# A change to a kernel

A Trainium2 kernel in Tile. Each change is traced through the code before it is run; then its result is given, and at the end why.

## The inputs

From the reference program:

~~~python
D_MODEL = 1024
BATCH = 1
SEQ = 1024
DEPTH = 2
D_MIX = D_MODEL
DN_HEADS = 4
DN_DK = 128
DN_DV = 128
DN_CONV = 4
DN_CHUNK = 64
DN_WIDTH = DN_HEADS * DN_DV
DN_KEY_WIDTH = DN_HEADS * DN_DK
GLA_HEADS = 4
GLA_DK = 64
GLA_DV = 128
GLA_GATE_RANK = 16
GLA_TAU = 16.0
GLA_CHUNK = 16
GLA_WIDTH = GLA_HEADS * GLA_DV
GLA_KEY_WIDTH = GLA_HEADS * GLA_DK
IN_SIZES = (DN_KEY_WIDTH, DN_KEY_WIDTH, DN_WIDTH,
            DN_WIDTH,
            DN_HEADS, DN_HEADS,
            GLA_KEY_WIDTH, GLA_KEY_WIDTH, GLA_WIDTH,
            GLA_WIDTH,
            GLA_GATE_RANK)
D_IN_PROJ = 3 * 512 + 512 + 4 + 4 + 256 + 256 + 512 + 512 + 16
DEEPNORM_ALPHA = (2.0 * DEPTH) ** 0.25
DEEPNORM_BETA = (8.0 * DEPTH) ** -0.25
NORM_EPS = 1e-6
GRID_W = 64
N_HEADS = 16
HEAD_DIM = D_MODEL // N_HEADS
NA_ROWS = 8
NA_COLS = 16
NA_QCOLS = NA_COLS
NA_KCOLS = 2 * NA_COLS
GQA_KV_HEADS = 4
GQA_GROUP = N_HEADS // GQA_KV_HEADS
Q_BLOCK = 128
ROPE_THETA = 10000.0
N_GROUPS = 4
TOP_K = 2
def setup_inputs(seed=0):
    out = dict(first_inputs(seed))
    for name, value in second_inputs(seed + 1).items():
        if name != "x":
            out[name + "_2"] = value
    return out
def setup_inputs(seed=0):
    import zlib
    import numpy as np
    out = dict(_drawn_inputs(seed))
    spreads = {}
    factors = {'gla_gate_b': 3.873,
     'dn_norm_g': 7.421,
     'gla_norm_g': 6.919,
     'ada_b_2': 4.082,
     'na_rpb_2': 8.0,
     'gqa_q_norm_2': 33.707,
     'gqa_k_norm_2': 28.215,
     'moe_b_group_2': 8.0,
     'moe_b_expert_2': 6.409}
    for name, (base, spread) in spreads.items():
        noise = np.random.default_rng([zlib.crc32(name.encode()), seed]).standard_normal(out[name].shape)
        drawn = base * np.exp(spread * noise) if base else spread * noise
        out[name] = __import__('jax').numpy.asarray(drawn.astype(out[name].dtype))
    for name, factor in factors.items():
        out[name] = (out[name] * factor).astype(out[name].dtype)
    return out
~~~

## The kernel

This version passes the check below. Parts that the changes do not touch are left out, as marked.

~~~python
import math
from contextlib import ExitStack, contextmanager
import numpy as np
import concourse.bass as bass
import concourse.tile as tile
from concourse import mybir
F32 = mybir.dt.float32
F32R = mybir.dt.float32r
BF16 = mybir.dt.bfloat16
I32 = mybir.dt.int32
U8 = mybir.dt.uint8
AF = mybir.ActivationFunctionType
ALU = mybir.AluOpType
AX = mybir.AxisListType
PSUM = bass.MemoryType.PSUM
DRAM = bass.MemoryType.DRAM
S = 1024
D = 1024
NT = 8
# ... lines 20 to 82 left out
class Flow:
# ... lines 84 to 91 left out
        self.wrote, self.read = {}, {}
# ... lines 93 to 121 left out
    def last(self, ap):
        return max((d[p][0] for p in parts(ap) for d in (self.wrote, self.read) if p in d), default=0.0)
# ... lines 124 to 140 left out
    def dma(self, out, in_, after=None):
        i = self.nc.sync.dma_start(out, in_)
        if after is not None:
            info = mybir.DependencyInfo(mybir.DependencyClass.Sync, mybir.DependencyReason.DATA)
            self.tc.add_manual_dep(i.ins, after.ins.name, info, reason="order")
        n = int(np.prod([int(s) for s in out.shape])) * 4
        start = max(self.clock["DMA"], self.ready("DMA", [out], [in_]))
        self.clock["DMA"] = start + n / 360e3
        end = self.clock["DMA"] + 2.0
        self.mark("DMA", end, [out], [in_])
        return end
    @contextmanager
    def aside(self):
        t = self.cur.time
        yield
        self.cur.time = t
    def set(self, ev, value=None, t=None):
        ev.t, ev.value = (self.cur.time if t is None else t), value
    def spawn(self, gen, prio):
        c = Chain(gen, prio)
        c.time = self.cur.time
        self.chains.append(c)
        self.chains.sort(key=lambda c: c.prio)
        return c.done
# ... lines 165 to 169 left out
    def until(self, t):
        if t > self.cur.time:
            self.cur.time = t
            yield
# ... lines 174 to 208 left out
    def rows(self, j=128):
# ... lines 210 to 254 left out
    def give(self, *bufs):
        for b in bufs:
            if b.user is not None:
                b.user.held -= b.n
            for j in range(b.n):
                self.free[b.i + j] = self.flow.last(b.ap)
def several(arena, n, user=None, dt=F32):
    bufs = []
    for _ in range(n):
        bufs.append((yield from arena.take(user, dt=dt)))
    return bufs
# ... lines 266 to 272 left out
    return bass.AP(tensor=vec.tensor, offset=vec.offset + off, ap=[[0, 128], [1, n]])
# ... lines 274 to 277 left out
    after = (i[:, None] > i[None, :]).astype(np.float32)
# ... lines 279 to 294 left out
def setup(ctx, tc, I):
    K = Ctx()
    K.tc, K.nc, K.I = tc, tc.nc, I
    nc = K.nc
    K.const = ctx.enter_context(tc.tile_pool(name="const", bufs=1))
    arena = ctx.enter_context(tc.tile_pool(name="arena", bufs=1))
    ps = ctx.enter_context(tc.tile_pool(name="ps", bufs=1, space=PSUM))
    K.dram = ctx.enter_context(tc.tile_pool(name="dram", bufs=1, space=DRAM))
    K.F = F = Flow(tc)
    K.A = Arena(F, N_SLOTS, lambda i, n, dt: arena.tile([128, 1024], dt, name="slot", tag=f"slot{i}"), fresh=True)
    small = arena.tile([128, N_SMALL * 32], F32, name="small")
    K.small = Arena(F, N_SMALL, lambda i, n, dt: small[:, i * 32:(i + n) * 32])
    bank_ = ps.tile([128, 8 * 512], F32, name="banks")
    K.banks = Arena(F, 8, lambda i, n, dt: bank_[:, i * 512:(i + n) * 512])
    c = K.const.tile([128, 3 * 128 + 2], F32, name="c32")
    nc.sync.dma_start(c, I["k_f32"])
    K.ident, K.upto, K.after, K.heads = c[:, 0:128], c[:, 128:256], c[:, 256:384], c[:, 384:386]
    K.ones = K.const.tile([128, 128], F32, name="ones")
# ... lines 313 to 319 left out
    V = K.F.vector
    b = sm(K, 2 * n)
    w, t = b.f[:, 0:n].bitcast(I32), b.f[:, n:2 * n]
    V.tensor_scalar(w, x.bitcast(I32), 1, None, op0=ALU.logical_shift_right)
# ... lines 324 to 326 left out
    for _ in range(3):
# ... lines 328 to 335 left out
def split(K, hi, lo, src, scale=None, pool=False):
    F = K.F
    if scale is None:
        F.scalar.activation(hi, src, AF.Copy)
        (F.gpsimd if pool else F.vector).tensor_sub(lo, src, hi.bitcast(F32))
    else:
        F.scalar.activation(hi, src, AF.Copy, scale=scale)
        F.vector.scalar_tensor_tensor(lo, src, scale, hi.bitcast(F32), op0=ALU.mult, op1=ALU.subtract)
class Weights:
    def __init__(self, K):
        self.K, self.queue, self.raw, self.ready, self.limit, self.out = K, [], [], [], 3, 0
        self.user = K.A.user(-1, 0)
    def ask(self, srcs, shape, scale=None):
        self.queue.append((srcs, shape, scale))
    def load(self):
        K = self.K
# ... lines 352 to 361 left out
    def split(self):
        K = self.K
        while True:
            if not self.raw:
                yield lambda: self.raw
            b, scale, t = self.raw[0]
            yield from K.F.until(t)
            w = yield from several(K.A, 2, self.user, F32R)
            split(K, w[0].r, w[1].r, b.f, scale)
            K.A.give(b)
            e = Event()
            K.F.set(e, w)
            self.raw.pop(0)
            self.ready.append(e)
# ... lines 376 to 385 left out
def ask_cols(K, w, col, scale=None):
# ... lines 387 to 390 left out
        self.K = K
# ... lines 392 to 399 left out
        for _ in range(KD):
# ... lines 401 to 408 left out
    def give(self):
        self.K.A.give(*self.hi, *self.lo)
        self.K.F.set(self.free)
# ... lines 412 to 428 left out
def turn(K, dst, src, cols=None):
    F = K.F
    ps, n = [], src.shape[0]
# ... lines 432 to 446 left out
def fill_xt(K, X, x, t, cols=None, pool=False):
    F = K.F
# ... lines 449 to 473 left out
    F = K.F
# ... lines 475 to 486 left out
def affine(K, g, b, out, ready, mod=None, n=0):
    V = K.F.vector
# ... lines 489 to 501 left out
    nc, I, F = K.nc, K.I, K.F
    P = Ctx()
    if l == 0:
        K.dnm = K.const.tile([128, 128], BF16, name="dnm")
        K.eye16 = K.const.tile([64, 256], BF16, name="eye16")
        K.glm = K.const.tile([128, 5, 128], U8, name="glm")
        K.upto_r = K.const.tile([128, 128], F32R, name="upto_r")
# ... lines 509 to 515 left out
        K.solve_d = [[K.dram.tile([NT * PITCH], F32, name=f"solve{n}{i}") for i in "lt"] for n in range(2)]
# ... lines 517 to 533 left out
        F.vector.tensor_scalar(t, t, 0.5, None, op0=ALU.mult)
# ... lines 535 to 547 left out
    F = K.F
    F.vector.scalar_tensor_tensor(out_ln, x, -1.0, x, op0=ALU.mult, op1=ALU.min)
    F.scalar.activation(out_ln, out_ln, AF.Exp)
    F.scalar.activation(out_ln, out_ln, AF.Ln, bias=1.0)
# ... lines 552 to 561 left out
    F, T, V = K.F, K.F.tensor, K.F.vector
# ... lines 563 to 583 left out
    V.tensor_scalar(P.beta, P.beta, 1.0, None, op0=ALU.add)
# ... lines 585 to 588 left out
    V.scalar_tensor_tensor(t, y, 0.0, t, op0=ALU.max, op1=ALU.add)
# ... lines 590 to 621 left out
        V.scalar_tensor_tensor(lf, lf, 0.0, ls.f, op0=ALU.min, op1=ALU.subtract)
# ... lines 623 to 627 left out
    F, V = K.F, K.F.vector
# ... lines 629 to 653 left out
def proj(K, X, user, ev, gate=False, scale=1.0):
    F = K.F
# ... lines 656 to 686 left out
    def __init__(self, oT, k, late=False):
        self.oT, self.k, self.late, self.done = oT, k, late, Event()
    def put(self, K, z, user):
        F = K.F
# ... lines 691 to 701 left out
def head_out(K, o, ss, z, gain, dst, user, by=None):
    F, V = K.F, K.F.vector
# ... lines 704 to 715 left out
        V.scalar_tensor_tensor(zs, p.f, gain, zs, op0=ALU.mult, op1=ALU.mult)
# ... lines 717 to 722 left out
    return bass.AP(tensor=d.tensor, offset=d.offset + c0 * PITCH, ap=[[128, 128], [PITCH, n], [1, 128]])
def blocks_of(d, c0, n):
    return bass.AP(tensor=d.tensor, offset=d.offset + c0 * PITCH, ap=[[PITCH // 8, 8 * n], [128, 16], [1, 16]])
def solve(K, H, b, kT, g2, sL, D, L, W):
    F, T, V = K.F, K.F.tensor, K.F.vector
    cs = slice(4 * b, 4 * b + 4)
    cols = slice(512 * b, 512 * b + 512)
    D, L = D.rows()[:, cs], L.rows()[:, cs]
# ... lines 731 to 745 left out
    ps = slice(32 * b, 32 * b + 32)
# ... lines 747 to 750 left out
    M, TL, TT, Q = (x.rows()[:, cs] for x in H.work)
# ... lines 752 to 804 left out
    F, V = K.F, K.F.vector
# ... lines 806 to 821 left out
    F, V = K.F, K.F.vector
    sq = yield from K.A.take(user)
    F.gpsimd.tensor_mul(sq.f, x.f, x.f)
    V.tensor_reduce(ss, sq.rows(), axis=AX.X, op=ALU.add)
# ... lines 826 to 828 left out
def delta_head(K, P, l, h, evs, user, prio, dst):
    F, T, V = K.F, K.F.tensor, K.F.vector
    A = K.A
# ... lines 832 to 834 left out
        g2.append((yield from A.take(user, dt=F32R)))
# ... lines 836 to 849 left out
    for _ in range(3):
        work.append((yield from A.take(user)))
    D, L, W = work
    H = Ctx()
# ... lines 854 to 893 left out
    M, TL, TT, Q = H.work
# ... lines 895 to 915 left out
    for c in range(NT):
# ... lines 917 to 941 left out
        with F.aside():
            T.matmul(poa, at.rows()[:, c], vn.f, start=True, stop=True)
            oc = o.rows()[:, c]
            if c:
                F.scalar.activation(oc, poq, AF.Copy, scale=P.eG[:, h, c:c + 1])
                V.tensor_add(oc, poa, oc)
            else:
                F.scalar.activation(oc, poa, AF.Copy)
# ... lines 950 to 964 left out
    F, V = K.F, K.F.vector
# ... lines 966 to 986 left out
def gla_pair(K, P, l, pr, evs, user, prio, dsts):
    F, T, V, A = K.F, K.F.tensor, K.F.vector, K.A
    yield P.gl_ready
    B = yield from A.take(user)
    for g in range(2):
# ... lines 992 to 996 left out
        F.scalar.activation(B.f[:, g * 512:g * 512 + 512], p.f, AF.Copy)
# ... lines 998 to 1006 left out
    for i in range(2):
        at.append((yield from A.take(user)))
        with F.aside():
# ... lines 1010 to 1022 left out
    F.spawn(levels(), prio - 0.1)
    for n in range(6, 0, -1):
# ... lines 1025 to 1029 left out
        if n > 4:
# ... lines 1031 to 1041 left out
            with F.aside():
                for i in range(2):
                    for m, s in enumerate(starts):
# ... lines 1045 to 1047 left out
                        else:
                            F.scalar.activation(at[i].rows()[s:s + h, :, s + h:s + 2 * h], pv[o:o + h], AF.Copy)
                K.banks.give(p)
        else:
            for g in range(2):
                for i in range(2):
# ... lines 1054 to 1059 left out
                    with F.aside():
# ... lines 1061 to 1077 left out
    with F.aside():
# ... lines 1079 to 1091 left out
    with F.aside():
# ... lines 1093 to 1104 left out
    for c in range(NT):
# ... lines 1106 to 1117 left out
        with F.aside():
            for i in range(2):
# ... lines 1120 to 1126 left out
                F.scalar.activation(o[i].rows()[:, c], pof, AF.Copy)
# ... lines 1128 to 1139 left out
def hybrid_layer(K, l, P, X, outs, prio):
    F = K.F
# ... lines 1142 to 1146 left out
    for kind, i in (("d", 0), ("d", 1), ("g", 0), ("d", 2), ("d", 3), ("g", 1)):
        u = K.A.user(prio + n, DN_PEAK if kind == "d" else GLA_PEAK)
        if kind == "d":
# ... lines 1150 to 1152 left out
            work = [conv_silu(K, P, X, 4 + i, u, evs["k"]), conv_silu(K, P, X, i, u, evs["q"]),
                    conv_silu(K, P, X, 8 + i, u, evs["v"]), proj(K, X, u, evs["z"], gate=True)]
            done.append(F.spawn(delta_head(K, P, l, i, evs, u, prio + n, outs[i]), prio + n))
        else:
# ... lines 1157 to 1164 left out
            work += [proj(K, X, u, evs[f"z{j}"], gate=True) for j in range(2)]
            done.append(F.spawn(gla_pair(K, P, l, i, evs, u, prio + n, outs[4 + 2 * i:6 + 2 * i]), prio + n))
# ... lines 1167 to 1175 left out
    F.spawn(feed(), prio + 50)
# ... lines 1177 to 1184 left out
def load_wout(K, w, X, user, out, X2, gain=None):
    yield X.free
    raws, gn = [], None
    if gain is not None:
        gn, t = yield from load_rows(K, user, gain)
        yield from K.F.until(t)
        K.F.scalar.activation(gn.f, gn.f, AF.Identity, bias=K.ones[:, 0:1])
    for k in range(KD):
        b = yield from K.A.take(user)
        raws.append((b, K.F.dma(b.f, w[k * 128:(k + 1) * 128, :])))
        if k:
            yield from split_wout(K, raws[k - 1], user, out, gn)
    yield from split_wout(K, raws[-1], user, out, gn)
    if gn is not None:
        K.A.give(gn)
    if X2 is not None:
        X2.user.peak = 2 * KD
def split_wout(K, raw, user, out, gn):
    b, t = raw
    w = yield from several(K.A, 2, user, F32R)
    yield from K.F.until(t)
    with K.F.aside():
        if gn is not None:
            K.F.vector.tensor_mul(b.f, b.f, gn.f)
        split(K, w[0].r, w[1].r, b.f)
        K.A.give(b)
    out.append(w)
def normalise(K, x, eps, src=None, mid=None):
    F, V = K.F, K.F.vector
# ... lines 1214 to 1220 left out
    if mid is not None:
        mid()
# ... lines 1223 to 1225 left out
    F.scalar.activation(x, src, AF.Identity, bias=r[:, 2:3], scale=r[:, 1:2])
    if mid is not None:
        return s, r[:, 1:2], r[:, 2:3]
    K.small.give(s)
# ... lines 1230 to 1236 stand in the diff
        for v in (self.g, self.b):
            r, t = yield from load_rows(K, user, v)
            yield from K.F.until(t)
            K.F.scalar.activation(r.f, r.f, AF.Copy, scale=ALPHA)
            self.rows.append(r)
        if self.mod is not None:
# ... lines 1243 to 1246 left out
            yield from K.F.until(t)
# ... lines 1248 to 1253 left out
    def affine(self, K, x, fast=0):
        P, V = K.F.gpsimd, K.F.vector
        (V if fast > 1 else P).tensor_mul(x.f, x.f, self.rows[0].f)
        (V if fast > 0 else P).tensor_add(x.f, x.f, self.rows[1].f)
    def put(self, K, x, t, user):
        V = K.F.vector
        if self.mod is not None:
            h = yield from K.A.take(user)
            with K.F.aside():
                V.tensor_mul(h.f, x.f, self.rows[2].f)
# ... lines 1264 to 1269 stand in the diff
            K.F.dma(self.x[t * 128:(t + 1) * 128, :], x.f)
    def tile(self, K, x, t):
        F = K.F
        e = F.dma(x.f, self.x[t * 128:(t + 1) * 128, :])
        yield from F.until(e)
        if self.rows:
            self.affine(K, x)
        elif not self.early:
            F.scalar.activation(x.f, x.f, AF.Copy, scale=ALPHA)
    def leave(self, K):
        K.A.give(*self.rows)
        self.rows = []
def out_proj_ln(K, oT, outs, wout, rows, eps, after, post, user, prio, freed=None):
    F, T, V, A = K.F, K.F.tensor, K.F.vector, K.A
    early, late = [o for o in outs if not o.late], [o for o in outs if o.late]
# ... lines 1285 to 1288 left out
    def load():
        for o in early:
            yield o.done
        for t in range(NT):
# ... lines 1293 to 1299 left out
            yield from F.until(tr)
            w = yield from several(A, 2, user, F32R)
            split(K, w[0].r[:, :ne * 128], w[1].r[:, :ne * 128], raw.f[:, :ne * 128])
# ... lines 1303 to 1307 left out
    F.spawn(load(), prio - 0.5)
# ... lines 1309 to 1325 left out
    def one(t, hi, lo, x, there):
        ps = []
        cut = slice(t * 128, (t + 1) * 128)
        for n in range(2):
            p = yield from K.banks.take()
            ps.append(p)
# ... lines 1332 to 1337 left out
        for o in late:
# ... lines 1339 to 1341 left out
        for n in range(2):
            p, s = ps[n], slice(n * 512, n * 512 + 512)
            for o in late:
# ... lines 1345 to 1347 left out
            with F.aside():
                V.tensor_add(x.f[:, s], x.f[:, s], p.f)
                K.banks.give(p)
                if n:
                    posts.append(F.spawn(finish(t, x), prio - 0.4 + 0.01 * t))
            yield
        A.give(hi, lo)
    for t in range(NT):
# ... lines 1356 to 1360 left out
        tiles.append(F.spawn(one(t, *ins.pop(0).value), prio + 0.01 * t))
    for e in tiles:
        yield e
# ... lines 1364 to 1370 stand in the diff
        yield e
    rows.leave(K)
    after.leave(K)
def first_xt(K, X, x_dram):
    F = K.F
# ... lines 1376 to 1380 left out
    for t in range(NT):
        yield from F.until(xs[t][1])
        yield from fill_xt(K, X, xs[t][0].f, t)
        K.A.give(xs[t][0])
class Next:
    def __init__(self, K, name, order, g, b, mod=None):
        self.K, self.X, self.pool = K, XT(K), False
        self.X.user = K.A.user(order, 0)
        self.cols, self.ready = K.const.tile([128, 16], F32, name=name), Event()
        K.F.spawn(affine(K, g, b, self.cols, self.ready, mod), order)
# ... lines 1391 to 1396 left out
def first_block(K, x_dram, x_bufs):
    F, I = K.F, K.I
    K.W = Weights(K)
    F.spawn(K.W.load(), -2)
    F.spawn(K.W.split(), -1)
    P = [hybrid_params(K, l) for l in range(2)]
    X = XT(K)
    F.spawn(first_xt(K, X, x_dram), 0)
    rows = Rows(x_dram)
    for l in range(2):
# ... lines 1407 to 1410 left out
        F.spawn(hybrid_layer(K, l, P[l], X, outs, prio), prio)
# ... lines 1412 to 1414 left out
        F.spawn(load_wout(K, I["w_out"][l], X, user, wout, N.X), prio + 60)
        yield X.free
        after = Rows(x_bufs[l], g, b)
        yield from out_proj_ln(K, oT, outs, wout, rows, 1e-6, after, N.post, user, prio + 70)
        rows, X = after, N.X
# ... lines 1420 to 1455 left out
    nc, I = K.nc, K.I
    K.iota = K.const.tile([128, 204], F32, name="iota")
    nc.sync.dma_start(K.iota, I["k_iota"])
    K.ones_b = K.const.tile([128, 128], BF16, name="ones_b")
    nc.vector.memset(K.ones_b, 1.0)
    K.before_b = K.const.tile([128, 128], BF16, name="before_b")
    nc.vector.tensor_sub(K.before_b, K.upto, K.ident)
    K.both = K.const.tile([128, NT, 32], BF16, name="both")
    K.cact = K.const.tile([128, 8], F32, name="c_act")
    K.mod_d = [K.dram.tile([6 * D], F32, name=f"mod{i}") for i in range(2)]
    K.modT = [K.const.tile([128, 48], F32, name=f"modT{i}") for i in range(2)]
    K.mod_ready, K.attending = [Event(), Event()], Event()
PACE = (3, 3)
PEAK, LOADS, FROM = 2, 1, 0
def modulation(K, order):
    I, F, T = K.I, K.F, K.F.tensor
# ... lines 1472 to 1474 left out
    yield from F.until(t)
# ... lines 1476 to 1496 left out
    F.spawn(load(), 144)
    for l in range(2):
        raw = K.dram.tile([6 * D], F32, name=f"modr{l}")
        t = 0
        for g in range(3):
            p = None
            for h in range(2):
                total = None
                for k in range(KD):
# ... lines 1506 to 1508 left out
                    yield from F.until(t)
                    if total is None:
                        F.scalar.activation(b.f, b.f, AF.Copy, scale=K.cact[:, k:k + 1])
# ... lines 1512 to 1516 left out
                    yield from F.until(F.clock["DVE"] + PACE[l])
# ... lines 1518 to 1531 left out
        yield from F.until(t)
        F.dma(ab.f[:48], I["ada_b_2"][l].rearrange("(r c) -> r c", c=128))
        t = F.dma(m.f[:48], raw.rearrange("(r c) -> r c", c=128))
        yield from F.until(t)
# ... lines 1536 to 1549 left out
def na_feed(K, X, pr, G, user):
    F, V, A, I = K.F, K.F.vector, K.A, K.I
    lo, up = slice(0, 64), slice(64, 128)
    w = yield from K.W.next()
    G.Q = yield from several(A, 2, user, F32R)
    Qv = [q.r.rearrange("p (b r c) -> p r b c", b=4, c=16) for q in G.Q]
    Qf = [q.f.rearrange("p (b r c) -> p r b c", b=4, c=16) for q in G.Q]
    for h in range(2):
# ... lines 1558 to 1560 left out
        with F.aside():
            F.scalar.activation(Qv[0][lo, s], pv[lo], AF.Copy)
            F.scalar.activation(Qv[1][up, s], pv[up], AF.Copy)
# ... lines 1564 to 1568 left out
    G.KH = yield from several(A, 2, user, F32R)
    G.KL = yield from several(A, 2, user, F32R)
    for h in range(2):
        s = slice(h * 512, h * 512 + 512)
        p = yield from gemm_cols(K, X, w, h)
        with F.aside():
            for o in (lo, up):
                F.scalar.activation(G.KH[0].r[o, s], p.f[lo], AF.Copy)
                F.scalar.activation(G.KH[1].r[o, s], p.f[up], AF.Copy)
# ... lines 1578 to 1583 left out
    vb = yield from several(A, 2, user)
    for h in range(2):
        p = yield from gemm_cols(K, X, w, h)
        pv = grid(p.f)
        with F.aside():
            for b in range(4):
# ... lines 1590 to 1593 left out
                else:
                    F.scalar.activation(d, s, AF.Copy)
# ... lines 1596 to 1598 left out
    yield from F.until(t)
    G.V = vb
# ... lines 1601 to 1608 left out
def na_tile(K, G, mask, f, b, po, user):
    F, T, V = K.F, K.F.tensor, K.F.vector
# ... lines 1611 to 1614 left out
    with F.aside():
# ... lines 1616 to 1622 left out
    ps = []
    for i in range(2):
# ... lines 1625 to 1628 left out
        ps.append(p)
    for i in range(2):
        sc, m = w[i], mm.f[:, 3 * i:3 * i + 3]
        V.tensor_tensor_reduce(out=sc, in0=ps[i].f[:, :384], in1=sc, scale=-1.0, scalar=BIG, op0=ALU.add, op1=ALU.min,
                               accum_out=m[:, 0:1])
        K.banks.give(ps[i])
        F.scalar.activation(sc, sc, AF.Exp, scale=-1.0, bias=m[:, 0:1], accum_out=m[:, 1:2])
# ... lines 1636 to 1640 left out
    for i in range(2):
# ... lines 1642 to 1647 left out
        else:
            F.scalar.activation(w[i], p.f[:, :384], AF.Copy)
# ... lines 1650 to 1658 left out
def na_mixer(K, X, outs, prio):
    F, A, I = K.F, K.A, K.I
    W = I["na_w_qkv_2"][0]
    base = A.user(prio, 6)
    K.W.limit = 4
# ... lines 1664 to 1673 left out
    for pr in range(8):
        G = Ctx()
# ... lines 1676 to 1685 left out
    for pr, (G, user) in enumerate(groups):
# ... lines 1687 to 1701 left out
        last = G
# ... lines 1703 to 1719 left out
    F, V = K.F, K.F.vector
# ... lines 1721 to 1725 left out
        V.tensor_scalar(g.f, g.f, scale, None, op0=ALU.mult)
# ... lines 1727 to 1737 left out
def gemm_rows(K, X, ws, t):
# ... lines 1739 to 1743 left out
    for k in range(KD):
        hi, lo = (a.rrows(256)[:, k % 4] for a in ws[k // 4])
        xh, xl = X.hi[k].r[:, s], X.lo[k].r[:, s]
# ... lines 1747 to 1752 left out
def normed(K, X, ws, tab, user, out):
    F, V, A = K.F, K.F.vector, K.A
    T = tab.f.rearrange("p (t n c) -> p t n c", n=4, c=32)
    halves = []
# ... lines 1757 to 1776 left out
    F, V = K.F, K.F.vector
# ... lines 1778 to 1803 left out
def gqa_tile(K, Q, KH, KL, q0, P):
    F, T, V = K.F, K.F.tensor, K.F.vector
# ... lines 1806 to 1812 left out
    F.scalar.activation(P, p.f, AF.Exp, bias=mm.f[:, 0:1], accum_out=mm.f[:, 1:2])
    K.banks.give(p)
    V.reciprocal(mm.f[:, 2:3], mm.f[:, 1:2])
    F.scalar.activation(P, P, AF.Copy, scale=mm.f[:, 2:3])
    K.small.give(mm)
    Pv = P.rearrange("p (c j) -> p c j", j=128)
    for n in range(2):
# ... lines 1820 to 1824 left out
        else:
            F.scalar.activation(Pv[:, 0:4], p.rows(), AF.Copy)
        K.banks.give(p)
def gqa_close(K, tiles, PT, runs, Vb, c, oS, q, dst, Q):
    F, T = K.F, K.F.tensor
# ... lines 1830 to 1847 left out
def gqa_mixer(K, X, outs, prio, l=0):
    F, V, A, I = K.F, K.F.vector, K.A, K.I
# ... lines 1850 to 1853 left out
    K.W.limit = 4
# ... lines 1855 to 1860 left out
    yield from F.until(t)
# ... lines 1862 to 1864 left out
    KH = yield from several(A, 4, base, F32R)
    KL = yield from several(A, 4, base, F32R)
    Vb = yield from several(K.A, 2, base)
    half = lambda i: slice(64 * i, 64 * i + 64)
    k_ready, heads = Event(), []
    def k_out(pair, h, p):
        s = slice(h * 512, h * 512 + 512)
        yield
        for i in range(2):
            for o in range(2):
                F.scalar.activation(KH[2 * pair + i].r[half(o), s], p.f[half(i)], AF.Copy)
            for o in range(2):
                V.tensor_sub(KL[2 * pair + i].r[half(o), s], p.f[half(i)], KH[2 * pair + i].f[half(i), s])
    def values(ws):
        for t in range(NT):
            p = yield from gemm_rows(K, X, ws, t)
            with F.aside():
                F.scalar.activation(Vb[t // 4].rows(256)[:, t % 4], p.f[:, :256], AF.Copy)
# ... lines 1883 to 1885 left out
    def feed():
        ws = [(yield from K.W.next()), (yield from K.W.next())]
        wv = [(yield from K.W.next()), (yield from K.W.next())]
        K.W.limit = 2
        v = F.spawn(values(wv), prio + 51)
# ... lines 1891 to 1894 left out
        for c in range(4):
            Q = []
            hs, ls = half(0), half(1)
            def q_out(pair, h, p, Q=Q):
                s = slice(h * 512, h * 512 + 512)
                for i in range(2):
# ... lines 1901 to 1903 left out
                    F.scalar.activation(q.r[hs, s], p.f[half(i)], AF.Copy)
# ... lines 1905 to 1912 left out
    fed = F.spawn(feed(), prio + 50)
# ... lines 1914 to 1916 left out
    for _ in range(4):
        runs.append((0.0, (yield from several(A, 2, att))))
    own = [b for _, r in runs for b in r]
    open_, n, closed = [], 0, []
    for c in range(4):
# ... lines 1922 to 1925 left out
        for pr in range(2):
            Q = heads[c].value[2 * pr:2 * pr + 2]
            oS = yield from A.take(att)
            oS.left = NT
            for q in range(NT):
# ... lines 1931 to 1935 left out
                yield from F.until(t)
                tiles = []
                for i in range(2):
                    while len(open_) >= 8:
                        yield open_.pop(0)
                    e = F.spawn(gqa_tile(K, Q[i], KH[c], KL[c], q * 128, PT[i].f), prio + 2 + 0.01 * n)
# ... lines 1942 to 1944 left out
                closed.append(F.spawn(gqa_close(K, tiles, PT, runs, Vb, c, oS, q, outs[2 * c + pr], Q), prio + 4))
# ... lines 1946 to 1965 left out
def moe_front(K, l, user, R, keep):
    F, I, T, V, A = K.F, K.I, K.F.tensor, K.F.vector, K.A
    M = Ctx()
    g, b = I["ln_g_2"][l, 0], I["ln_b_2"][l, 0]
    M.user = A.user(user.order - 1, 2)
    M.w = yield from A.take(user)
    wr = M.w.f[:, 0:288].rearrange("p (k c) -> p k c", c=36)
    bias = M.w.f[:, 288:324]
    M.lg = M.w.f[:, 324:612].rearrange("p (t c) -> p t c", c=36)
    wg = M.w.f[:, 612:900].rearrange("p (k c) -> p k c", c=36)
    total = M.w.f[:, 900:936]
# ... lines 1977 to 1980 left out
    yield from F.until(t)
# ... lines 1982 to 1997 left out
    M.there = [Event() for _ in range(NT)]
    def post(t, x):
        xT = yield from A.take(M.user)
        ps = [bank(K), bank(K)]
        for n in range(2):
            transposes(K, ps[n], x.rows()[:, 4 * n:4 * n + 4])
        def copies():
            F.scalar.activation(xT.rows()[:, 0:4], ps[0].rows(), AF.Copy)
            V.tensor_copy(xT.rows()[:, 4:8], ps[1].rows())
            K.banks.give(*ps)
        s, scale, shift = normalise(K, x.f, 1e-5, mid=copies)
# ... lines 2009 to 2013 left out
        V.scalar_tensor_tensor(M.lg[:, t], p.f[:, :36], scale, a.f[:, 0:36], op0=ALU.mult, op1=ALU.add)
# ... lines 2015 to 2017 left out
        F.set(M.there[t])
    M.post = post
    M.tmp = yield from several(A, 2, user)
    M.routed = F.spawn(route(K, M, M.tmp, keep, R), user.order)
    return M
def first_max(K, T, x, io):
    V = K.F.vector
    nt, n = x.shape[1], x.shape[2]
    m, e, r = T([128, nt]), T([128, nt, n]), T([128, nt])
    V.tensor_reduce(m, x, axis=AX.X, op=ALU.max)
    V.tensor_tensor(e, x, spread(m, n), op=ALU.is_equal)
    V.tensor_mul(e, e, rep(io, nt))
    V.tensor_reduce(r, e, axis=AX.X, op=ALU.min)
    V.tensor_tensor(e, rep(io, nt), spread(r, n), op=ALU.is_equal)
    return m, e
def route(K, M, tmp, keep, out):
    F, V, PE, A = K.F, K.F.vector, K.F.tensor, K.F.scalar
    io = K.iota
    out.rank = keep([128, 2, NT])
    out.val = [keep([128, NT, 64]) for _ in range(2)]
    out.count, out.gate = keep([32, 1]), out.keep([128, 32])
    pp = pf = None
    for t0, t1 in ((0, NT - 2), (NT - 2, NT)):
        for e in M.there[t0:t1]:
# ... lines 2042 to 2044 left out
        lg, le = M.lg[:, ts, 0:4], M.lg[:, ts, 4:36]
# ... lines 2046 to 2090 left out
        for n in range(2 * t0, 2 * t1):
            t, k = n // 2, n % 2
            R = sm(K, 128)
# ... lines 2094 to 2096 left out
    out.tok, out.tok_f = places(K, out.keep, out.gate, pf.f[:, 0:64])
    V.tensor_copy(out.count, pp.f[:32, 256:257])
    K.banks.give(pp, pf)
def places(K, T, gate, p):
    V = K.F.vector
    c, n = gate.shape
# ... lines 2103 to 2105 left out
    V.scalar_tensor_tensor(d[:, 1], d[:, 0], -1.0, d[:, 1], op0=ALU.add, op1=ALU.add)
    tok = T([c, n], I32)
    V.tensor_copy(tok, d[:, 1])
    V.tensor_copy(gate, p[:, n:2 * n])
# ... lines 2110 to 2116 stand in the diff
class Experts:
    def __init__(self, K, l):
        self.K, self.l = K, l
        self.limit, self.out, self.ahead, self.go = 8, 0, 0, Event()
        self.raw, self.there = [], [[Event() for _ in range(12)] for _ in range(32)]
        self.user = K.A.user(5000, 0)
    def load(self):
        K = self.K
        for e in range(32):
            for u in range(12):
                while self.out >= self.limit:
                    yield lambda: self.out < self.limit
                self.out += 1
                w = units_of(K.I[EXPERT_W[u // 4]][self.l][e:e + 1], u // 4)
                b = yield from K.A.take(self.user)
                t = K.F.dma(b.f, w[:, u % 4])
                if u in PLAIN:
# ... lines 2134 to 2136 left out
    def split(self):
        K = self.K
        yield self.go
        while True:
            while not self.raw or self.ahead >= SPLIT:
                yield lambda: self.raw and self.ahead < SPLIT
            e, u, b, t = self.raw.pop(0)
            self.ahead += 1
            yield from K.F.until(t)
            w = yield from self.halves(b)
            K.F.set(self.there[e][u], w)
            if (e, u) == (31, 11):
                return
            yield
    def halves(self, b):
        K = self.K
        w = yield from several(K.A, 2, None, F32R)
        split(K, w[0].r, w[1].r, b.f)
        K.A.give(b)
        return w
    def of(self, e):
        g = Ctx()
        def get(i, n):
# ... lines 2160 to 2162 left out
        g.next, g.done = get, self.done
        return g
    def done(self, bufs):
        self.K.A.give(*bufs)
# ... lines 2167 to 2177 stand in the diff
    xv = x.f[:c].rearrange("p (n c j) -> p n j c", n=4, j=2)
    for g in range(2):
        p = yield from K.banks.take()
        for j in range(4):
            T.transpose(p.f[:, j * c:(j + 1) * c], xv[:, 2 * g + j // 2, j % 2], K.ident[:c, :c])
        if not g:
            F.scalar.activation(xf.f[:, 0:2 * c], p.f[:, 0:2 * c], AF.Copy)
        o, m = (0, 4 * c) if g else (2 * c, 2 * c)
        split(K, xh.r[:, 4 * g * c + o:4 * g * c + o + m], xl.r[:, 4 * g * c + o:4 * g * c + o + m], p.f[:, o:o + m])
        K.banks.give(p)
    A.give(x)
    def product(o, hi, lo, w, s, first, last):
        T.matmul(o, hi, w[0].r[:, s], start=first, stop=False)
        T.matmul(o, hi, w[1].r[:, s], start=False, stop=False)
        T.matmul(o, lo, w[0].r[:, s], start=False, stop=last)
    yield
    ps = []
    for i in range(2):
        p = yield from K.banks.take()
        for n in range(4):
            w = yield from get.next(i, n)
            for j in range(2):
# ... lines 2200 to 2202 left out
                else:
                    cut = slice(k * c, (k + 1) * c)
                    product(p.f[:c], xh.r[:, cut], xl.r[:, cut], w, s, k == 0, k == KD - 1)
            get.done(w)
            yield
        ps.append(p)
        if i == 0:
            a = yield from A.take()
            with F.aside():
                F.scalar.activation(a.f[:c, 0:512], p.f[:c], AF.Silu)
# ... lines 2213 to 2219 stand in the diff
    for f in range(4):
        T.transpose(p.f[:, f * c:(f + 1) * c], a.f[:c, f * 128:(f + 1) * 128], K.ident[:c, :c])
    hs = yield from A.take(dt=F32R)
    split(K, hs.r[:, 0:4 * c], hs.r[:, 512:512 + 4 * c], p.f[:, 0:4 * c])
# ... lines 2224 to 2227 left out
    if hold is not None:
        h = yield from several(A, 2, None, F32R)
        F.set(hold.near)
    yield
    ps = [(yield from K.banks.take()), (yield from K.banks.take())]
    for f in range(4):
        w = yield from get.next(2, f)
        for n in range(2):
            product(ps[n].f[:c], hh[:, f], hl[:, f], w, slice(n * 512, n * 512 + 512), f == 0, f == 3)
        get.done(w)
        if f < 3:
# ... lines 2239 to 2245 stand in the diff
            F.set(hold.half[n], h)
    A.give(hs)
    yield
# ... lines 2249 to 2258 stand in the diff
    F.gpsimd.memset(x.f[:c], 0.0)
    K.fetched = F.gpsimd.indirect_dma_start(out=x.f[:c], out_offset=None, in_=rows, in_offset=bass.IndirectOffsetOnAxis(ap=tok[:c], axis=0),
                                bounds_check=S - 1, oob_is_err=False)
    return x
def moe_experts(K, l, W, R, gn, rows, Y, prio, first, hold, there):
    F = K.F
    xs = []
    def ahead():
        for e in range(32):
            while len(xs) >= 2:
                yield lambda: len(xs) < 2
            x = yield from gather(K, R.tok[:, e:e + 1], rows)
# ... lines 2271 to 2273 left out
    F.spawn(ahead(), prio)
    while len(xs) < 2:
        yield lambda: len(xs) == 2
    yield from first()
    open_ = []
    for e in range(32):
# ... lines 2280 to 2285 left out
        g = expert(K, W.of(e), R.tok[:, e:e + 1], R.gate[:, e:e + 1], gn, rows, Y, x, hold if e == 31 else None)
        open_.append(F.spawn(g, prio + 1 + e))
    while len(open_) > 1:
        yield open_.pop(0)
    F.set(there)
    yield open_[0]
MAX_EXTRA = (2 * S - 2 * (PLACES + 1)) // PLACES + 2
# ... lines 2293 to 2308 stand in the diff
    tc, nc, F, V, PE = K.tc, K.nc, K.F, K.F.vector, K.F.tensor
    io, m = K.iota, -(-(S - PLACES) // PLACES)
    lim, ex, exT = T([32, m]), T([128, 64]), T([32, 128])
    V.tensor_scalar(lim, io[:32, 0:m], float(PLACES), float(PLACES), op0=ALU.mult, op1=ALU.add)
    V.tensor_tensor(lim, R.count.to_broadcast([32, m]), lim, op=ALU.is_gt)
# ... lines 2314 to 2330 left out
        V.tensor_scalar(sel, io[:, 0:32], cur[:, 1:2], None, op0=ALU.is_equal)
    V.tensor_copy(cur[:, 0:1], io[:, 0:1])
    block()
    n = nc.values_load(num[0:1, 0:1], min_val=0, max_val=MAX_EXTRA)
# ... lines 2335 to 2340 stand in the diff
            k, t0 = n // 2, 4 * (n % 2)
            oh = sm(K, 4 * PLACES)
            ohv = oh.f.rearrange("p (t j) -> p t j", t=4)
            V.tensor_tensor(ohv, rep(io[:, 0:PLACES], 4), spread(rk[:, k, t0:t0 + 4], PLACES), op=ALU.is_equal)
            for t in range(4):
                PE.matmul(p.f[:PLACES, 0:64], ohv[:, t], R.val[k][:, t0 + t], start=(n + t == 0), stop=(n + t == 6))
            K.small.give(oh)
        V.tensor_mul(d, p.f[:PLACES, 0:64].rearrange("p (c e) -> p c e", c=2), rep(sel[:PLACES], 2))
        V.tensor_reduce(gate[:, 0:2], d, axis=AX.X, op=ALU.add)
        tok, _ = places(K, T, gate[:, 2:3], gate[:, 0:2])
# ... lines 2351 to 2357 stand in the diff
def moe_ln(K, l, Y, last, hold, there, x_out, N, user, prio):
    F, T, V, A, I = K.F, K.F.tensor, K.F.vector, K.A, K.I
    ins, done = [], []
    def load():
        yield there
        for t in range(NT):
            user.peak = user.held + min(AHEAD, NT - t)
            x = yield from A.take(user)
            ins.append((x, F.dma(x.f, Y[t * 128:(t + 1) * 128, :])))
        user.peak = 0
    def one(t, x, e):
        yield from F.until(e)
        p = yield from K.banks.take(n=2)
        halves = [slice(n * 512, n * 512 + 512) for n in range(2)]
        whole = N is None or t < ALL
        if whole:
            for s in halves:
                T.matmul(p.f[:, s], K.ident, x.f[:, s], start=True, stop=False)
            yield
        for e, s in zip(hold.half, halves):
            yield e
            for i in range(2):
                T.matmul(p.f[:, s], last[:PLACES, t], e.value[i].r[:PLACES, s], start=(i == 0 and not whole), stop=(i == 1))
# ... lines 2381 to 2397 left out
    F.spawn(load(), prio)
    yield hold.near
    if N is None:
        gt, _ = yield from load_rows(K, user, I["ln_g_2"][l, 1])
        bt, t = yield from load_rows(K, user, I["ln_b_2"][l, 1])
    for t in range(NT):
        while len(ins) <= t:
            yield lambda: len(ins) > t
        if t == 2:
            yield hold.half[1]
        done.append(F.spawn(one(t, *ins[t]), prio + 1 + 0.1 * t))
    for e in done:
        yield e
    A.give(*hold.half[1].value)
    if N is None:
        A.give(gt, bt)
def moe_layer(K, l, M, R, kept, W, rows, Y, x_out, N, user, prio):
    F, A = K.F, K.A
    yield M.routed
    A.give(M.w, *M.tmp)
    A.leave(M.user)
    gn, t = yield from load_rows(K, user, K.mod_d[l][5 * D:6 * D])
    F.scalar.activation(gn.f, gn.f, AF.Identity, bias=K.ones[:, 0:1])
    hold, there = Ctx(), Event()
    hold.near, hold.half = Event(), (Event(), Event())
    last_one = yield from A.take(user, dt=F32R)
    def first():
        ex = yield from several(K.A, 1)
        moe_extra(K, l, R, Bump(ex), gn, rows, Y)
        A.give(*ex, *kept)
        W.limit = 22
        F.set(W.go)
        c = sm(K, 8)
        F.vector.tensor_scalar(c.f[:, 0:8], K.iota[:, 0:8], -128.0, R.tok_f[:, 31:32], op0=ALU.mult, op1=ALU.add)
        F.vector.tensor_tensor(last_one.rrows(), rep(K.iota[:, 0:128], NT), spread(c.f[:, 0:8], 128), op=ALU.is_equal)
        K.small.give(c)
    ln = F.spawn(moe_ln(K, l, Y, last_one.rrows(), hold, there, x_out, N, user, prio + 200), prio + 200)
    yield from moe_experts(K, l, W, R, gn, rows, Y, prio + 110, first, hold, there)
    K.small.give(R.small)
    A.give(gn)
# ... lines 2438 to 2443 left out
    F.spawn(close(), prio + 200)
def block_2_layer(K, l, X, rows, x_mid, x_out, N, prio):
    F, A, I = K.F, K.A, K.I
    oT = K.dram.tile([D, S], F32, name=f"oTm{l}")
    outs = [Out(oT, k, k == 7) for k in range(KD)]
    F.spawn((na_mixer if l == 0 else gqa_mixer)(K, X, outs, prio), prio)
# ... lines 2450 to 2452 left out
    F.spawn(load_wout(K, w_o, X, user, wout, None, K.mod_d[l][2 * D:3 * D]), prio + 60)
# ... lines 2454 to 2457 left out
    F.spawn(W.load(), prio + 100)
    F.spawn(W.split(), prio + 101)
    kept, R = (yield from several(A, 2, user)), Ctx()
    R.small = yield from K.small.take(n=4)
    R.keep = Bump([R.small])
    M = yield from moe_front(K, l, user, R, Bump(kept))
# ... lines 2464 to 2469 stand in the diff
    yield from moe_layer(K, l, M, R, kept, W, x_mid, Y, x_out, N, user, prio)
def whole(tc, I, O):
    with ExitStack() as ctx:
# ... lines 2473 to 2483 left out
        K.F.spawn(main(), 0)
        K.F.spawn(modulation(K, 90), 145)
# ... lines 2486 to 2492 left out
def kernel(**inputs):
# ... lines 2494 to 2497 left out
    def give(name, a):
        a = np.ascontiguousarray(a)
        arrays[f"in_{name}"] = a
        I[name] = nc.dram_tensor(f"in_{name}", a.shape, mybir.dt.from_np(a.dtype), kind="ExternalInput").ap()
# ... lines 2502 to 2515 left out
~~~

## The check

Each version is built for the chip and then run in the instruction-level simulator with its race detector on. The run must end, and the outputs must be finite and agree with the reference within bounds. A version can fail by a data race, a semaphore race, a deadlock, NaN or inf, wrong values, a read of memory that it has not written, or a refusal by the build. The simulator fills memory that was never written with NaN and refuses most reads of bytes that still belong to an earlier tile. Tile gives a tile its slot at its first write; tiles of one tag take their slots in the order in which the code first writes them, while other ready work may be reordered; a deadlock over slots is found when the kernel is built. The race detector takes semaphore waits and drains, with what follows from them, as order. Queue order serves between TensorE's matmuls and transposes, except in the row-tile case below; on another engine it does not order a compute instruction's write after an earlier compute instruction's read, whatever the distance. It also counts as data races, when nothing orders them, two engines on one PSUM bank and 32-partition quadrant, reads included; two matmuls from different row tiles of one tiling mode into one bank and quadrant; and two Pool instructions in which different Q7 cores both read or both write the same 16 partitions, the cores being counted from each operand's start partition. A wait on an engine's compute instruction covers its earlier compute instructions. Most reads of SBUF or PSUM bytes last written under another tensor's name are refused, padding included.

## Change 1, to the kernel above

~~~diff
--- before.py
+++ after.py
@@ -1230,7 +1230,7 @@
 class Rows:
     def __init__(self, x, g=None, b=None, early=False, also=None, mod=None):
         self.x, self.g, self.b, self.early, self.also, self.mod = x, g, b, early, also, mod
-        self.rows = []
+        self.rows, self.late = [], None
     def prepare(self, K, user, write=False):
         if self.g is None or self.early != write:
             return
@@ -1264,6 +1264,8 @@
                 V.tensor_add(h.f, h.f, self.rows[3].f)
                 K.F.dma(self.also[t * 128:(t + 1) * 128, :], h.f)
                 K.A.give(h)
+        if self.late is not None and t >= NT - 2:
+            yield self.late
         with K.F.aside():
             if self.early:
                 self.affine(K, x)
@@ -1364,7 +1366,7 @@
     for k in range(KD):
         A.give(*wout[k])
     if freed is not None:
-        freed.limit = 20
+        freed.limit = 16
     for o in late:
         A.give(*o.done.value)
     for e in posts:
@@ -2110,7 +2112,7 @@
     return tok, d[:, 1]
 PLACES = 128
 EXPERT_W = ("moe_w_gate_2", "moe_w_up_2", "moe_w_down_2")
-PLAIN = (0, 4)
+PLAIN = (0,)
 SPLIT = 6
 def units_of(w, i):
     return w.rearrange("o (n p j) f -> p (o n) (j f)", n=4, j=2 if i < 2 else 1)
@@ -2167,11 +2169,12 @@
         self.out -= 1
         if len(bufs) > 1:
             self.ahead -= 1
-def expert(K, get, tok, gate, gn, rows, Y, x=None, hold=None):
+def expert(K, get, tok, gate, gn, rows, Y, x=None, hold=None, later=True):
     F, T, V, A = K.F, K.F.tensor, K.F.vector, K.A
     c = PLACES
     if x is None:
         x = yield from gather(K, tok, rows)
+        yield from get.first()
     yield
     xh, xl = yield from several(A, 2, None, F32R)
     xf = sm(K, 2 * c)
@@ -2213,7 +2216,7 @@
                 K.banks.give(p)
     A.give(xh, xl)
     K.small.give(xf)
-    V.tensor_mul(a.f[:c, 0:512], a.f[:c, 0:512], ps[1].f[:c])
+    V.scalar_tensor_tensor(a.f[:c, 0:512], a.f[:c, 0:512], gate[:c], ps[1].f[:c], op0=ALU.mult, op1=ALU.mult)
     K.banks.give(ps[1])
     yield
     p = yield from K.banks.take()
@@ -2239,7 +2242,11 @@
             yield
     for n in range(2):
         s = slice(n * 512, n * 512 + 512)
-        V.scalar_tensor_tensor(y.f[:c, s], ps[n].f[:c], gate[:c], gn.f[:c, s], op0=ALU.mult, op1=ALU.mult)
+        if hold is not None:
+            V.tensor_mul(y.f[:c, s], ps[n].f[:c], gn.f[:c, s])
+        else:
+            with F.aside():
+                F.scalar.activation(y.f[:c, s], ps[n].f[:c], AF.Copy)
         K.banks.give(ps[n])
         if hold is not None:
             split(K, h[0].r[:c, s], h[1].r[:c, s], y.f[:c, s])
@@ -2249,10 +2256,17 @@
     if hold is not None:
         A.give(y)
         return
+    def stored():
+        yield from F.until(F.last(y.f))
+        A.give(y)
     with F.aside():
+        F.gpsimd.tensor_mul(y.f[:c], y.f[:c], gn.f[:c])
         F.gpsimd.indirect_dma_start(out=Y, out_offset=bass.IndirectOffsetOnAxis(ap=tok[:c], axis=0), in_=y.f[:c], in_offset=None,
                                     bounds_check=S - 1, oob_is_err=False, compute_op=ALU.add)
-    A.give(y)
+    if later:
+        F.spawn(stored(), 0)
+    else:
+        A.give(y)
 def gather(K, tok, rows):
     F, c = K.F, PLACES
     x = yield from K.A.take()
@@ -2293,16 +2307,22 @@
 class Direct(Experts):
     def __init__(self, K, l, e):
         self.K, self.l, self.e = K, l, e
+        self.b, self.w = [], []
+    def ask(self, i):
+        K = self.K
+        w = units_of(K.I[EXPERT_W[i]][self.l][bass.ds(self.e, 1)], i)
+        self.b.append((yield from several(K.A, 4)))
+        for m in range(4):
+            K.F.dma(self.b[i][m].f, w[:, m])
+    def first(self):
+        for n in range(4):
+            b = self.b[0][n]
+            self.w.append((b,) if n in PLAIN else (yield from self.halves(b)))
     def next(self, i, n):
-        K = self.K
-        if n == 0:
-            w = units_of(K.I[EXPERT_W[i]][self.l][bass.ds(self.e, 1)], i)
-            self.b = yield from several(K.A, 4)
-            for m in range(4):
-                K.F.dma(self.b[m].f, w[:, m], K.fetched if i else None)
-        if 4 * i + n in PLAIN:
-            return (self.b[n],)
-        return (yield from self.halves(self.b[n]))
+        if i == 0:
+            return self.w[n]
+        b = self.b[i][n]
+        return (b,) if 4 * i + n in PLAIN else (yield from self.halves(b))
     def done(self, bufs):
         self.K.A.give(*bufs)
 def moe_extra(K, l, R, T, gn, rows, Y):
@@ -2335,6 +2355,10 @@
     rk, d, gate = T([128, 2, NT]), T([PLACES, 2, 32]), T([PLACES, 3])
     with tc.For_i(0, n, 1):
         e = nc.values_load(num[0:1, 1:2], engines=[mybir.EngineType.SP], min_val=0, max_val=31)
+        w = Direct(K, l, e)
+        for i in range(3):
+            for _ in w.ask(i):
+                pass
         V.tensor_scalar(rk, R.rank, cur[:, 2:3], None, op0=ALU.subtract)
         p = bank(K)
         for n in range(4):
@@ -2351,7 +2375,7 @@
         K.banks.give(p)
         V.tensor_scalar(cur[:, 0:1], cur[:, 0:1], 1.0, None, op0=ALU.add)
         block()
-        for _ in expert(K, Direct(K, l, e), tok, gate[:, 2:3], gn, rows, Y):
+        for _ in expert(K, w, tok, gate[:, 2:3], gn, rows, Y, later=False):
             pass
 AHEAD = 4
 ALL = 4
@@ -2464,6 +2488,7 @@
     Y = K.dram.tile([S, D], F32, name=f"Y{l}")
     mod = K.mod_d[l][4 * D:5 * D], K.mod_d[l][3 * D:4 * D]
     mid = Rows(Y, I["ln_g_2"][l, 0], I["ln_b_2"][l, 0], early=True, also=x_mid, mod=mod)
+    mid.late = M.routed
     user.peak = 39
     yield from out_proj_ln(K, oT, outs, wout, rows, None, mid, M.post, user, prio + 70, freed=W)
     user.peak = 0
~~~

### Trace

1. Hunks in order.
   - `Rows`: adds `self.late`; `put` waits on it for t = 6 and 7.
   - `out_proj_ln`: `freed.limit` goes from 20 to 16 slots of 4 KiB.
   - `PLAIN`: `(0, 4)` becomes `(0,)`, so unit 4 (i = 1, n = 0) is now split.
   - `expert`: new `get.first()` and `later`; the gate moves to the product into `a`; `y` is evacuated by ScalarE, then multiplied by `gn` on GpSimd; `stored()` delays the give of `y`.
   - `Direct`: `ask` loads 12 raw buffers, `first` prepares the four units of i = 0, `next` splits the rest; the `K.fetched` dependency goes.
   - `moe_extra`: builds `Direct` at the top of the loop body and passes `later=False`.
   - `block_2_layer`: `mid.late = M.routed`.

2. `mid.late`: can `put` for t = 6 wait on something that needs `put` for t = 6? `M.routed` ends after `for e in M.there[t0:t1]`, with `F.set(M.there[t])` made inside `post`. In `put`, `self.affine(K, x)` and `V.tensor_mul(h.f, x.f, self.rows[2].f)` need a normalised `x`, which for this layer comes out of `post` through `normalise(K, x.f, 1e-5, mid=copies)`. That makes post precede put for the same tile, so `there[6]` does not depend on `put` for t = 6, nor `there[7]` on `put` for t = 7. The body of `finish` is left out; nothing printed makes a cycle.

3. Limit 16 and the slots of the extra loop. Old peak of the direct expert near i = 0: `xh`, `xl`, 4 raw and 2 halves, 8 slots. New: 12 raw from `ask`; `first` turns three raws into pairs, giving 12 − 3 + 6 = 15; with `x`, `xh` and `xl` that is 18. Ten more are needed and four are freed by the limit. `for _ in w.ask(i): pass` would spin at build if `take` never finds a slot. `N_SLOTS` and the arena's other holders at that moment are not all printed, so the total cannot be formed and stays a lesser risk.

4. The loop register. `e = nc.values_load(num[0:1, 1:2], engines=[...SP]...)` stands before `w.ask(i)`, and `K.F.dma` issues on `nc.sync`, which is SP, so the register is live on the right engine. `block()`, which updates the block state, is traced later in the body. Dropping `K.fetched` removes only an order between the gather and weight loads into other buffers; the splits read their own raw tiles, which Tile orders by data. Nothing is lost here.

5. Gate and `y`. The product becomes a·gate·up: `scalar_tensor_tensor(a.f[:c, 0:512], a..., gate[:c], ps[1].f[:c], ...)` has one PSUM tensor input and a `[128,1]` scalar, legal for VectorE. The down product is linear, so gating rows before it equals gating after. `y` then gets `ps[n]` by ScalarE, and `F.gpsimd.tensor_mul(y.f[:c], y.f[:c], gn.f[:c])` touches only SBUF, as GpSimd must. The hold branch does `tensor_mul` by `gn` with one PSUM input. The values agree, and the scatter reads `y` after the multiply through Tile's dependency.

6. `stored()` gives `y` later in scheduling terms only; on the `later=False` path `A.give(y)` runs directly. `get.first()` is reached only for `x is None`; the ordinary experts pass `x` from `moe_experts`, so `Experts.of` needs no `first`.

7. `PLAIN = (0,)`. How do the operands of unit 4 change? In `Experts.load` the branch `if u in PLAIN` no longer catches u = 4, so by the printed `split` it becomes `w = yield from self.halves(b)`, a pair. In `Direct.next`, i = 1, n = 0 gives `4 * 1 + 0 = 4`, not in `PLAIN`, so again a pair. The accounting closes: `split` does `self.ahead += 1`, `done` subtracts for `len(bufs) > 1`.

8. What does the activation side hold for that unit? c = 128, `xh` and `xl` are fresh 1024-column tiles, and `xf` holds 2c = 256 columns.
   - g = 0: `xf.f[:, 0:256]` is copied; `o, m = (2 * c, 2 * c)` = (256, 256), so `split` writes `xh` and `xl` columns 256 to 511.
   - g = 1: `o, m = (0, 4 * c)` = (0, 512), so columns 512 to 1023.
   Columns 0 to 255 of `xh` and `xl` have no writer. That was the arrangement for two plain units: units 0 and 4 both cover k = 0 and 1, and a plain unit multiplies the fp32 copy. The diff leaves these lines as they were.

9. First trips of the product loop.
   - i = 0, n = 0: one buffer, the plain branch, k = 0 and 1.
   - i = 0, n = 1: k = 2 and 3, columns 256 to 511, written. n = 3 ends at column 1023, written.
   - i = 1, n = 0: a pair. The `else` branch takes `cut = slice(k * c, (k + 1) * c)`, 0 to 127 and then 128 to 255, and `product(p.f[:c], xh.r[:, cut], xl.r[:, cut], ...)` reads columns nobody wrote.
   - i = 1, n = 1 onward reads written columns.
   The condition that picks the branch lies in the left-out lines. `(b,)` against a pair is a printed mark of a plain unit, and `done` tests `len(bufs) > 1`. A pair on the `else` side is what `product`, with `w[0]` and `w[1]`, is shaped for.

10. Could another write fill columns 0 to 255? `xh, xl = yield from several(A, 2, None, F32R)` comes just before the two-pass loop, and the printed lines up to `A.give(xh, xl)` write them only through `split`. The arena is built with `fresh=True` and its allocator makes a new tile for the tag, so an older tile's bytes do not count as data of this one. The read falls on unwritten or foreign bytes in every expert, on any schedule.

11. Ranking. The unwritten read at i = 1, n = 0 is certain given the branch on the weight tuple. The slot total of step 3 is only possible trouble; were it real, it would show as a build that never ends. NaN would merely be a consequence of the unwritten read. Forecast: the version fails, with TensorE refused a read of `xh` columns 0 to 255.

Verdict before the run: it reads memory that it has not written, or goes out of bounds (chance of passing: 5 in 100).

### Result

The version read memory that it had not written, or went out of bounds.

~~~text
RuntimeError: Attempt to read data for sbuf tensor slot_16709 (id: 1203) accessed memory that's potentially conflicting with
  - slot_15100 (line 304, 
~~~

## Trying a fix

Steps 8 to 10 found this. The message, cut after "line 304", names `slot_16709` (id 1203) as read and `slot_15100`, made by the arena's allocator, as conflicting; it names no instruction. `xh` and `xl` need columns 0 to 255, which only their `split` can supply.

~~~diff
--- before.py
+++ after.py
@@ -2186,5 +2186,5 @@
         if not g:
             F.scalar.activation(xf.f[:, 0:2 * c], p.f[:, 0:2 * c], AF.Copy)
-        o, m = (0, 4 * c) if g else (2 * c, 2 * c)
+        o, m = 0, 4 * c
         split(K, xh.r[:, 4 * g * c + o:4 * g * c + o + m], xl.r[:, 4 * g * c + o:4 * g * c + o + m], p.f[:, o:o + m])
         K.banks.give(p)
~~~

Both passes now split 512 columns, so `xh` and `xl` are written from 0 to 1023 before either projection, for ordinary and extra experts alike. `xf` stays for the plain unit 0, and unit 4 stays split. No slot or bank is added, and the failing version already built and reached the simulator. The left-out branch likely tests the tuple's length. A later fault in `Direct` or the new store path could still show, but nothing printed points to one. Chance of passing: 88 in 100.

The patched version passed the check.

The pass bears out that columns 0 to 255 lacked a writer; the patched version was not run on a chip. The patch cures the fault, keeps unit 4 split, and costs 256 more columns of `split` at g = 0. Putting 4 back into `PLAIN` should also remove the read, though it was not run and gives up that hunk. The forecast's branch test is a guess at left-out lines. No run tested the other hunks alone.

## Why change 1 failed

The deciding rule is the check's: most reads of SBUF or PSUM bytes last written under another tensor's name are refused, and this one was. In the passing kernel `PLAIN = (0, 4)` kept k = 0 and 1 on the `xf` copy for both products, so the narrow `split` was enough. On a chip (not run) the failing code feeds leftover bytes into every expert's up product, so the values would be wrong.

The trace in hindsight. Steps 7 to 10 decided it. The branch condition was left out, and the results agree with the inferred one. Step 3 is false in "`xh`, `xl`, 4 raw and 2 halves, 8 slots": at i = 0 unit 0 was plain, and `get.done(w)` returned it before the next split, so the most is 2 + 3 + 2 = 7. The old kernel does reach 8 at i = 1, n = 1, where `a` is held beside `xh`, `xl`, 3 raw and 2 halves, so "Ten more are needed", 18 against 8, stands as far as the printed lines go; for the down product the lines that take `y` and give back `a` are left out. The doubt there over space is settled for the checker: the patched version keeps `ask` and limit 16, and was built and run. Its pass also shows that the wait on `mid.late`, weighed in step 2, closes no cycle.

To carry over. When a change sends work down another path, list the bytes of each operand that the new path reads, and find the earlier line that writes each of them under that tensor's name. Where a writer skipped some because the old path did not read them, widen it, have another line write them before the read, or do not read them.
